# Two-layer hybrid transformer with forgetting attention, retention heads and gated FFN

A Trainium2 kernel in Tile, and a series of changes to it. Each change is traced through the code, then its result is given.

The kernel keeps the residual as eight `h` tiles and runs one list of steps, `plan`, built by `layer` for both layers. Each dense job loads a weight tile `raw`, splits it into `whi` and `wlo`, and accumulates three matmuls per 128-row step and column range in PSUM. Attention and retention steps are placed among the dense steps by `merge`, so that PE has work while DVE and Activation handle softmax, rotary and gating. Pools give each tag a fixed number of slots, and Tile makes the waits between engines. PE runs in the order of the code through `manual_schedule`, while the other engines may be reordered.

## The inputs

The reference program's inputs, by name, type and shape:

~~~text
x: float32 [1, 512, 1024]
meta_tokens: float32 [16, 1024]
attn_norm: float32 [2, 1024]
w_in: float32 [2, 1024, 3592]
b_fgate: float32 [2, 8]
ret_gn: float32 [2, 512]
w_out: float32 [2, 1024, 1024]
ffn_norm: float32 [2, 1024]
w_gate: float32 [2, 1024, 2816]
w_up: float32 [2, 1024, 2816]
w_down: float32 [2, 2816, 1024]
final_norm: float32 [1024]
~~~

## The kernel

This version passes the check below.

~~~python
import math
from contextlib import ExitStack
import numpy as np
import concourse.bass as bass
import concourse.tile as tile
from concourse import mybir
from concourse._compat import with_exitstack
F32 = mybir.dt.float32
F32R = mybir.dt.float32r
AF = mybir.ActivationFunctionType
ALU = mybir.AluOpType
D = 1024
NK = D // 128
SEQ = 512
META = 16
T = SEQ + META
DEPTH = 2
FH = 8
FP = FH // 2
RH = 4
DFF = 2816
NF = DFF // 128
ROUNDS = ((0, 8), (8, 16), (16, 22))
EPS = 1e-6
NBLK = SEQ // 128
PAD = 128 - META
TP = PAD + T
GAMMA = tuple(1.0 - 2.0 ** (-5 - h) for h in range(RH))
NEG = -1.0e30
HALF = T // 2
@with_exitstack
def hybrid_kernel(ctx, tc, x_t, w_in, w_fl, w_out, w_gate, w_up, w_down, vecs, b_fg, rope, decay, mask, ident, out_t):
    nc = tc.nc
    const = ctx.enter_context(tc.tile_pool(name="const", bufs=1))
    state = ctx.enter_context(tc.tile_pool(name="state", bufs=1))
    wp = ctx.enter_context(tc.tile_pool(name="wp", bufs=2))
    att = ctx.enter_context(tc.tile_pool(name="att", bufs=1))
    tmp = ctx.enter_context(tc.tile_pool(name="tmp", bufs=2))
    psd = ctx.enter_context(tc.tile_pool(name="psd", bufs=2, space=bass.MemoryType.PSUM))
    psa = ctx.enter_context(tc.tile_pool(name="psa", bufs=4, space=bass.MemoryType.PSUM))
    h = [state.tile([128, T], F32, name=f"h{k}") for k in range(NK)]
    idt = const.tile([128, 128], F32, name="idt")
    nc.gpsimd.dma_start(idt, ident)
    msk = const.tile([128, 128], F32, name="msk")
    nc.gpsimd.dma_start(msk, mask)
    vec = const.tile([128, vecs.shape[1]], F32, name="vec")
    nc.sync.dma_start(vec, vecs)
    bfg = const.tile([FH, DEPTH], F32, name="bfg")
    nc.gpsimd.dma_start(bfg, b_fg)
    ones = const.tile([128, 128], F32R, name="ones")
    nc.vector.memset(ones.bitcast(F32), 1.0)
    epsc = const.tile([128, 1], F32, name="epsc")
    nc.vector.memset(epsc, EPS)
    onec = const.tile([128, 1], F32, name="onec")
    nc.vector.memset(onec, 1.0)
    p_tiles = [state.tile([128, TP], F32, name=f"p{i}") for i in range(4)]
    pm_tiles = [state.tile([META, 128], F32, name=f"pm{i}") for i in range(2)]
    vt_tiles = [state.tile([128, TP], F32, name=f"vt{i}") for i in range(1)]
    for t in vt_tiles + pm_tiles + p_tiles:
        nc.vector.memset(t, 0.0)
    rot = {"p": 0, "pm": 0, "vt": 0}
    def take(lst, key):
        t = lst[rot[key] % len(lst)]
        rot[key] += 1
        return t
    def sv(t, real, p0=0, p1=128):
        if real:
            return t[p0:p1, META:T]
        return t[p0:p1, 0:T].rearrange("p (a b) -> p a b", a=2)
    def pv(ps, real, p0=0, p1=128):
        if real:
            return ps[p0:p1, 0, 0:SEQ]
        return ps[p0:p1, :, 0:HALF]
    def pieces(real):
        if real:
            return [(META, T)]
        return [(0, HALF), (HALF, T)]
    def vcol(c):
        return vec[:, c:c + 1]
    def split(hi, lo, src):
        nc.scalar.copy(hi, src)
        nc.vector.tensor_sub(lo, src, hi.bitcast(F32))
    jobs = []
    def fetch(j):
        job = jobs[j]
        if "raw" not in job:
            n = job["src"].shape[1]
            job["raw"] = wp.tile([128, NK, 128], F32, name="raw", tag="raw", bufs=3)
            for c0 in range(0, n, 4 if j == 0 else n):
                c1 = min(n, c0 + (4 if j == 0 else n))
                nc.sync.dma_start(job["raw"][:, c0:c1], job["src"][:, c0:c1])
    def convert(j):
        if j >= len(jobs) or "w" in jobs[j]:
            return
        job = jobs[j]
        fetch(j)
        n = job["src"].shape[1]
        hi = wp.tile([128, NK, 128], F32R, name="whi", tag="whi")
        lo = wp.tile([128, NK, 128], F32R, name="wlo", tag="wlo")
        sub = nc.gpsimd.tensor_sub if job["pool"] else nc.vector.tensor_sub
        for c0 in range(0, n, 4):
            c1 = min(n, c0 + 4)
            nc.scalar.copy(hi[:, c0:c1], job["raw"][:, c0:c1])
            sub(lo[:, c0:c1], job["raw"][:, c0:c1], hi[:, c0:c1].bitcast(F32))
        job["w"] = (hi, lo)
    def dense_steps(src, parts, pool=False, banks=False):
        j = len(jobs)
        jobs.append({"src": src, "pool": pool})
        def chunk(k0, k, n, xs, cols, ps, done):
            def go():
                convert(j)
                if k + k0 == 0:
                    convert(j + 1)
                if k == 0:
                    t = [psum_a() for _ in cols] if banks else psum()
                    ps.append(t)
                    ps.append(t if banks else [t[:, b] for b in range(2)])
                hi, lo = jobs[j]["w"]
                xh, xl = xs(k)
                for i, (w, x) in enumerate(((hi, xh), (hi, xl), (lo, xh))):
                    for b, (c0, c1) in enumerate(cols):
                        nc.tensor.matmul(ps[1][b][:, 0:c1 - c0], w[:, k0 + k, :], x[:, c0:c1],
                                         start=(k == 0 and i == 0), stop=(k == n - 1 and i == 2))
                if k == n - 1:
                    done(ps[0])
            return go
        steps = []
        for k0, xs, n, cols, done in parts:
            ps = []
            steps += [chunk(k0, k, n, xs, cols, ps, done) for k in range(n)]
        return steps
    def run(steps):
        for f in steps:
            f()
    def spread(steps, a, b):
        d = (b - a) / max(len(steps) - 1, 1)
        return [(a + i * d, f) for i, f in enumerate(steps)]
    def merge(base, *placed):
        todo = sorted((p for group in placed for p in group), key=lambda p: p[0])
        out = []
        for i, f in enumerate(base):
            while todo and todo[0][0] <= i:
                out.append(todo.pop(0)[1])
            out.append(f)
        return out + [f for _, f in todo]
    def psum():
        return psd.tile([128, 2, 512], F32, name="psd", tag="psd")
    def psum_a():
        return psa.tile([128, 512], F32, name="psa", tag="psa")
    tags = {"tq": ("w", 5), "xsw": ("w", 5), "sq": ("w", 5), "sd": ("w", 5), "ol": ("w", 5), "z": ("w", 5),
            "z2": ("w", 5), "sqh": ("w", 5), "sql": ("w", 5), "r": ("w", 5),
            "mixt": ("mixt", 1), "vr": ("vr", 1), "d": ("d", 2), "sg": ("sg", 1), "R": ("R", 1), "nwt": ("nwt", 1), "ss": ("nwt", 1)}
    def tt(name, dt=F32):
        tag, bufs = tags[name]
        return tmp.tile([128, T], dt, name=name, tag=tag, bufs=bufs)
    def at(tag, dt=F32R, shape=(128, T), bufs=None):
        return att.tile(list(shape), dt, name=tag, tag=tag, bufs=bufs)
    def col_parts(src, cols):
        c_all = slice(cols[0][0], cols[-1][1])
        sh = tt("sqh", F32R)
        sl = tt("sql", F32R)
        split(sh[:, c_all], sl[:, c_all], src[:, c_all])
        return sh, sl
    def col_rstd(parts, n, cols, rname):
        c_all = slice(cols[0][0], cols[-1][1])
        views = [psum_a()[:, 0:c1 - c0] for c0, c1 in cols]
        for i, s in enumerate(parts):
            for v, (c0, c1) in zip(views, cols):
                nc.tensor.matmul(v, ones, s[:, c0:c1], start=(i == 0), stop=(i == 1))
        r = tt(rname)
        a = tt("nwt")
        for v, (c0, c1) in zip(views, cols):
            nc.scalar.activation(r[:, c0:c1], v, AF.Ln, bias=epsc, scale=1.0 / n)
        nc.scalar.activation(r[:, c_all], r[:, c_all], AF.Exp, scale=-0.5)
        nc.vector.tensor_mul(a[:, c_all], r[:, c_all], r[:, c_all])
        for v, (c0, c1) in zip(views, cols):
            nc.vector.scalar_tensor_tensor(a[:, c0:c1], v, n * EPS, a[:, c0:c1], ALU.add, ALU.mult)
        nc.vector.scalar_tensor_tensor(r[:, c_all], a[:, c_all], 3.0 * n, r[:, c_all], ALU.subtract, ALU.mult)
        return r
    RSC = -1.0 / (2.0 * D)
    FULL = ((0, HALF), (HALF, T))
    REAL = ((META, T),)
    def scale_split(st, gcol, cols):
        c = slice(cols[0][0], cols[-1][1])
        st["x"] = []
        for k in range(NK):
            xh = state.tile([128, T], F32R, name=f"xh{k}", tag=f"xh{k}")
            xl = state.tile([128, T], F32R, name=f"xl{k}", tag=f"xl{k}")
            g = vcol(gcol + k)
            nc.scalar.activation(xh[:, c], h[k][:, c], AF.Copy, scale=g)
            nc.vector.scalar_tensor_tensor(xl[:, c], h[k][:, c], g, xh[:, c].bitcast(F32),
                                           ALU.mult, ALU.subtract)
            st["x"].append((xh, xl))
    def squares(st, cols):
        c = slice(cols[0][0], cols[-1][1])
        acc = tt("ss")
        for k in range(NK):
            if k == 0:
                nc.scalar.activation(acc[:, c], h[0][:, c], AF.Square)
            else:
                sq = tt("sq")
                nc.scalar.activation(sq[:, c], h[k][:, c], AF.Square)
                nc.vector.tensor_add(acc[:, c], acc[:, c], sq[:, c])
        st["parts"] = col_parts(acc, cols)
    def rstd(st, cols, rname="R"):
        st["R"] = col_rstd(st["parts"], D, cols, rname)
    FTAGS = [(f"mxh{i}", f"mxl{i}") for i in range(4)] + [("qs0", "qs1"), ("kh0", "kh1"), ("kl0", "kl1"),
                                                          ("rqh", "rql")]
    def f_tile(i):
        return at(FTAGS[i][0]), at(FTAGS[i][1])
    V_ATTN, V_FFN, V_FIN, V_GN = 0, 2 * NK, 4 * NK, 5 * NK
    ROWS = ((0, 64), (64, 128))
    def forget_gates(l, st):
        wfr = wp.tile([128, NK, FH], F32, name="wfr", tag="wfr", bufs=1)
        nc.sync.dma_start(wfr, w_fl[l])
        wf = at("pth", shape=(128, NK, 128))
        nc.gpsimd.memset(wf.bitcast(F32), 0.0)
        split(wf[:, :, 0:FH], wf[:, :, 32:32 + FH], wfr)
        psf = [psum_a() for _ in FULL]
        for i in range(2 * NK):
            k, part = i // 2, i % 2
            for ps, (c0, c1) in zip(psf, FULL):
                nc.tensor.matmul(ps[:, 0:c1 - c0], wf[:, k, :], st["x"][k][part][:, c0:c1],
                                 start=(i == 0), stop=(i == 2 * NK - 1))
        z = tt("z")[0:FH]
        z2 = tt("z2")[0:FH]
        for ps, (c0, c1) in zip(psf, FULL):
            nc.scalar.copy(z2[:, c0:c1], ps[32:32 + FH, 0:c1 - c0])
            nc.vector.tensor_add(z[:, c0:c1], ps[0:FH, 0:c1 - c0], z2[:, c0:c1])
        st["z"] = z
    def forget_sums(l, st):
        z = st["z"]
        z2 = tt("z2")[0:FH]
        nbfg = tmp.tile([FH, 1], F32, name="nbfg", tag="nbfg")
        nc.vector.tensor_scalar_mul(nbfg, bfg[:, l:l + 1], -1.0)
        nc.vector.scalar_tensor_tensor(z, z, RSC, st["R"][0:FH, :], ALU.mult, ALU.mult)
        nc.scalar.activation(z2, z, AF.Abs, bias=bfg[:, l:l + 1])
        nc.scalar.activation(z2, z2, AF.Exp, scale=-1.0)
        nc.scalar.activation(z2, z2, AF.Ln, bias=onec[0:FH])
        nc.scalar.activation(z, z, AF.Relu, scale=-1.0, bias=nbfg)
        nc.vector.tensor_add(z, z, z2)
        nc.vector.tensor_tensor_scan(z2, z, z, 0.0, ALU.add, ALU.max)
        st["cdr"] = tc.dram_tile([FH, T], F32, name=f"cdr{l}")
        nc.sync.dma_start(st["cdr"], z2)
    def silu(t, last=False):
        nc.scalar.activation(t, t, AF.Silu)
        if last:
            tc.keep_in_program_order(nc.scalar.preload_act_table_set("natural_log_exp_and_others"))
    def transpose_into(src, offs, parts=128, width=128):
        out = []
        for j0 in range(0, len(offs), 4):
            grp = offs[j0:j0 + 4]
            ps = psum_a()
            for j, o in enumerate(grp):
                nc.tensor.transpose(ps[:, 128 * j:128 * j + parts], src[:, o:o + width], idt[0:parts, 0:parts])
            out.append((j0, len(grp), ps[:, 0:128 * len(grp)].rearrange("p (j q) -> p j q", j=len(grp))))
        return out
    def fox_dense(l, g, ly, real, st):
        QC = REAL if real else FULL
        def q_done(ps):
            tq = tt("tq")
            nc.vector.scalar_tensor_tensor(sv(tq, real), pv(ps, real), RSC / 8.0, sv(ly["R"], real), ALU.mult, ALU.mult)
            st["q"] = []
            for s in range(2):
                t = at(f"qs{s}")
                a0, a1 = ROWS[s]
                b0, b1 = ROWS[1 - s]
                nc.scalar.copy(sv(t, real, a0, a1), sv(tq, real, a0, a1))
                nc.vector.tensor_sub(sv(t, real, b0, b1), sv(tq, real, a0, a1), sv(t, real, a0, a1).bitcast(F32))
                st["q"].append(t)
        def k_done(ps):
            tk = tt("tq")
            nc.vector.scalar_tensor_tensor(sv(tk, False), pv(ps, False), RSC, sv(ly["R"], False), ALU.mult, ALU.mult)
            st["k"] = []
            for s in range(2):
                kh = at(f"kh{s}")
                kl = at(f"kl{s}")
                a0, a1 = ROWS[s]
                for b0, b1 in (ROWS[s], ROWS[1 - s]):
                    nc.scalar.copy(kh[b0:b1, :], tk[a0:a1, :])
                    nc.vector.tensor_sub(kl[b0:b1, :], tk[a0:a1, :], kh[a0:a1, :].bitcast(F32))
                st["k"].append((kh, kl))
        def v_done(ps):
            vt = take(vt_tiles, "vt")
            for t, (c0, c1) in zip(ps, FULL):
                nc.vector.scalar_tensor_tensor(vt[:, PAD + c0:PAD + c1], t[:, 0:c1 - c0], RSC, ly["R"][:, c0:c1],
                                               ALU.mult, ALU.mult)
            st["vt"] = vt
        return [dense_steps(w_in[l, 3 * g + i], [(0, lambda k: ly["x"][k], NK, c, f)], l + g > 0 or i == 2, i == 2)
                for i, (c, f) in enumerate(((QC, q_done), (FULL, k_done), (FULL, v_done)))]
    def fox_steps(g, st, ly, real):
        blocks = list(range(0 if real else -1, NBLK))
        todo = [(s, b) for s in range(2) for b in blocks]
        info = {}
        def values():
            st["v"] = [at(f"vv{s}", shape=(128, 5, 128)) for s in range(2)]
            for j0, n, p3 in transpose_into(st["vt"], [128 * j for j in range(5)]):
                for s in range(2):
                    v = st["v"][s][:, j0:j0 + n]
                    a0, a1 = ROWS[s]
                    b0, b1 = ROWS[1 - s]
                    nc.scalar.copy(v[:, :, a0:a1], p3[:, :, a0:a1])
                    nc.vector.tensor_sub(v[:, :, b0:b1], p3[:, :, a0:a1], v[:, :, a0:a1].bitcast(F32))
            st["mt"] = tt("mixt")
        def span(b):
            nq = META if b < 0 else 128
            nk = META if b < 0 else META + 128 * (b + 1)
            return nq, nk, (0 if b < 0 else META + 128 * b)
        def scores(s, b):
            nq, nk, q0 = span(b)
            if b == blocks[0]:
                bc = at("bc", F32, bufs=2)
                hd = 2 * g + s
                nc.sync.dma_start(bc, ly["cdr"][hd:hd + 1, :].partition_broadcast(128))
                st["bc"] = bc
            bc = st["bc"]
            segs = FULL if nk == T else ((0, nk),)
            pt = take(pm_tiles, "pm") if b < 0 else take(p_tiles, "p")
            mins = []
            for c0, c1 in segs:
                sc = psum_a()
                for i, kk in enumerate(st["k"][s]):
                    nc.tensor.matmul(sc[:, 0:c1 - c0], st["q"][s][:, q0:q0 + 128], kk[:, c0:c1],
                                     start=(i == 0), stop=(i == 1))
                if c1 == nk:
                    diag = sc[0:nq, c1 - c0 - nq:c1 - c0]
                    nc.vector.tensor_add(diag, diag, msk[0:nq, 0:nq])
                nm = tmp.tile([128, 1], F32, name="nmax", tag="nmax", bufs=6)
                nc.vector.tensor_tensor_reduce(pt[:, PAD + c0:PAD + c1], sc[0:nq, 0:c1 - c0], bc[0:nq, c0:c1],
                                               -1.0, 3.0e38, ALU.add, ALU.min, nm[0:nq])
                mins.append(nm)
            nmax = mins[0]
            if len(mins) > 1:
                nc.vector.tensor_tensor(nmax, mins[0], mins[1], ALU.min)
            rsum = tmp.tile([128, 1], F32, name="rsum", tag="rsum", bufs=4)
            pr = pt[:, PAD:PAD + nk]
            nc.scalar.activation(pr, pr, AF.Exp, bias=nmax[0:nq], scale=-1.0, accum_out=rsum[0:nq])
            nc.vector.reciprocal(rsum[0:nq], rsum[0:nq])
            nc.vector.tensor_scalar_mul(pr, pr, rsum[0:nq])
            info[s, b] = pt
        def turn(s, b):
            nq, nk, q0 = span(b)
            if b == blocks[0]:
                st["pt"] = (at("pth", shape=(128, 5, T)), at("ptl", shape=(128, 5, T)))
            pth, ptl = st["pt"]
            for j0, n, p3 in transpose_into(info[s, b], [128 * j for j in range(b + 2)], nq):
                split(pth[:, j0:j0 + n, q0:q0 + nq], ptl[:, j0:j0 + n, q0:q0 + nq], p3[:, :, 0:nq])
        def product(s):
            mt, v, pt = st["mt"], st["v"][s], st["pt"]
            a0, a1 = ROWS[s]
            b0, b1 = ROWS[1 - s]
            ol = tt("ol")
            if not real:
                po = psum_a()
                for i, pp in enumerate(pt):
                    nc.tensor.matmul(po[:, 0:META], v[:, 0, :], pp[:, 0, 0:META], start=(i == 0), stop=(i == 1))
                nc.scalar.copy(ol[a0:a1, 0:META], po[b0:b1, 0:META])
                nc.vector.tensor_add(mt[a0:a1, 0:META], po[a0:a1, 0:META], ol[a0:a1, 0:META])
            po = psum_a()
            for j in range(5):
                c0 = max(0, 128 * (j - 1))
                for i, pp in enumerate(pt):
                    nc.tensor.matmul(po[:, c0:SEQ], v[:, j, :], pp[:, j, META + c0:T],
                                     start=(j == 0 and i == 0), stop=(j == 4 and i == 1))
            nc.scalar.copy(ol[a0:a1, META:T], po[b0:b1, :])
            nc.vector.tensor_add(mt[a0:a1, META:T], po[a0:a1, :], ol[a0:a1, META:T])
            if s == 1:
                mh, ml = f_tile(2 * (g % 2))
                split(sv(mh, real), sv(ml, real), sv(mt, real))
                st["mix"] = (mh, ml)
        steps = []
        n = len(todo)
        lag = 3
        for i in range(n + lag):
            if i < n:
                steps.append(lambda a=todo[i]: scores(*a))
            if i == 1:
                steps.append(values)
            if i >= lag:
                s, b = todo[i - lag]
                if s == 1 and b == blocks[0]:
                    steps.append(lambda: product(0))
                steps.append(lambda a=(s, b): turn(*a))
        steps.append(lambda: product(1))
        cut = len(steps) - lag - 1
        return steps[:cut], steps[cut:]
    KOFF = (0, 128, 256, 384, T - 128)
    def ret_dense(l, hd, ly, real, st, which):
        QC = REAL if real else FULL
        def rope_done(nm, rl):
            def go(ps):
                xsw = tt("xsw")
                nc.scalar.copy(sv(xsw, rl, 0, 64), pv(ps, rl, 64, 128))
                nc.scalar.copy(sv(xsw, rl, 64, 128), pv(ps, rl, 0, 64))
                nc.vector.tensor_mul(sv(xsw, rl), sv(xsw, rl), sv(ly["sr"], rl))
                t1 = tt("tq")
                nc.vector.tensor_mul(sv(t1, rl), pv(ps, rl), sv(ly["cr"], rl))
                nc.vector.tensor_add(sv(t1, rl), sv(t1, rl), sv(xsw, rl))
                th = at(nm + "h")
                tl = at(nm + "l")
                split(sv(th, rl), sv(tl, rl), sv(t1, rl))
                st[nm] = (th, tl)
            return go
        def v_done(ps):
            vr = tt("vr")
            nc.vector.scalar_tensor_tensor(sv(vr, False), pv(ps, False), RSC, sv(ly["R"], False), ALU.mult, ALU.mult)
            st["vr"] = vr
        def g_done(ps):
            sg = tt("sg")
            nc.vector.scalar_tensor_tensor(sv(sg, real), pv(ps, real), RSC, sv(ly["R"], real), ALU.mult, ALU.mult)
            silu(sv(sg, real), True)
            st["sg"] = sg
        base = 3 * FP + 4 * hd
        job = {"q": (0, QC, rope_done("rq", real)), "k": (1, FULL, rope_done("rk", False)),
               "v": (2, FULL, v_done), "g": (3, QC, g_done)}
        return sum([dense_steps(w_in[l, base + job[c][0]], [(0, lambda k: ly["x"][k], NK, job[c][1], job[c][2])], True)
                    for c in which], [])
    def ret_steps(l, hd, st, real):
        QC = REAL if real else FULL
        qlo = META if real else 0
        kept = {}
        def values():
            vh = at("rvh", shape=(128, 5, 128))
            vl = at("rvl", shape=(128, 5, 128))
            vc = at("vc", F32, shape=(128, 5, 128))
            mean = tmp.tile([128, 5, 1], F32, name="mean", tag="mean")
            for j0, n, p3 in transpose_into(st["vr"], KOFF):
                mn = mean[:, j0:j0 + n]
                nc.vector.tensor_reduce(mn, p3, axis=mybir.AxisListType.X, op=ALU.add)
                nc.vector.tensor_scalar_mul(mn, mn, 1.0 / 128.0)
                nc.vector.tensor_sub(vc[:, j0:j0 + n], p3, mn.to_broadcast([128, n, 128]))
            split(vh, vl, vc)
            st["rv"] = (vh, vl)
        def q_start(j):
            return max(qlo, KOFF[j] if j < 4 else SEQ)
        def scores(grp):
            if grp[0] == 0:
                dec = at("dec", F32, (128, T + META), 1)
                nc.gpsimd.dma_start(dec, decay[hd])
                st["dec"] = dec
            dec = st["dec"]
            (qh, ql), (kh, kl) = st["rq"], st["rk"]
            sd = tt("sd")
            used = 0
            ps = None
            reads = []
            for j in grp:
                q0 = q_start(j)
                d0 = T if j == 4 else q0 - KOFF[j]
                n = T - q0
                for c0, c1 in (((0, HALF), (HALF, n)) if n > 512 else ((0, n),)):
                    if ps is None or n > 512:
                        ps = psum_a()
                    off = used if len(grp) > 1 else 0
                    sc = ps[:, off:off + c1 - c0]
                    ko = KOFF[j]
                    for i, (a, b) in enumerate(((kh, qh), (kh, ql), (kl, qh))):
                        nc.tensor.matmul(sc, a[:, ko:ko + 128], b[:, q0 + c0:q0 + c1], start=(i == 0), stop=(i == 2))
                    reads.append((slice(used + c0, used + c1), sc, slice(d0 + c0, d0 + c1)))
                kept[j] = (used, grp[0])
                used += n
            for o, sc, dd in reads:
                nc.vector.tensor_mul(sd[:, o], sc, dec[:, dd])
            sh = at("rsh", bufs=2)
            sl = at("rsl", bufs=2)
            split(sh[:, 0:used], sl[:, 0:used], sd[:, 0:used])
            kept["t", grp[0]] = (sh, sl)
        def product(grp):
            vh, vl = st["rv"]
            if grp[0] == 0:
                st["po"] = psum_a()
                st["d"] = tt("d")
            po, d = st["po"], st["d"]
            for j in grp:
                used, g0 = kept[j]
                sh, sl = kept["t", g0]
                q0 = q_start(j)
                qa = max(q0, META)
                for i, (a, b) in enumerate(((vh, sh), (vh, sl), (vl, sh))):
                    nc.tensor.matmul(po[:, qa - META:SEQ], a[:, j, :], b[:, used + qa - q0:used + T - q0],
                                     start=(j == 0 and i == 0), stop=(j == 4 and i == 2))
                if j == 0 and not real:
                    pm = psum_a()
                    for i, (a, b) in enumerate(((vh, sh), (vh, sl), (vl, sh))):
                        nc.tensor.matmul(pm[:, 0:META], a[:, 0, :], b[:, 0:META], start=(i == 0), stop=(i == 2))
                    nc.scalar.copy(d[:, 0:META], pm[:, 0:META])
                if j == 4:
                    nc.scalar.copy(d[:, META:T], po)
                    sq = tt("sq")
                    nc.scalar.activation(sv(sq, real), sv(d, real), AF.Square)
                    st["parts"] = col_parts(sq, QC)
        def head_norm():
            d = st["d"]
            r = col_rstd(st["parts"], 128, QC, "r")
            gn = tmp.tile([128, 1], F32, name="gn", tag="gn")
            nc.vector.tensor_scalar_mul(gn, vcol(V_GN + l * RH + hd), -1.0 / 256.0)
            nc.vector.scalar_tensor_tensor(sv(d, real), sv(d, real), gn, sv(r, real), ALU.mult, ALU.mult)
        def gate():
            d, sg = st["d"], st["sg"]
            nc.vector.tensor_mul(sv(d, real), sv(d, real), sv(sg, real))
            mh, ml = f_tile(2 * (hd % 2) + 1)
            split(sv(mh, real), sv(ml, real), sv(d, real))
            st["mix"] = (mh, ml)
        G = ((0,), (1,), (2, 3, 4))
        return [values] + [lambda g=g: scores(g) for g in G] + [lambda g=g: product(g) for g in G] + [head_norm, gate]
    def add_h(m, real):
        def go(ps):
            nc.vector.tensor_add(sv(h[m], real), pv(ps, real), sv(h[m], real))
        return go
    def out_proj(l, rnd, mix, real):
        cols = REAL if real else FULL
        xs = lambda k: mix[k]["mix"]
        return sum([dense_steps(w_out[l, rnd, m2], [(4 * s, xs, 4, cols, add_h(2 * m2 + s, real)) for s in range(2)],
                                True) for m2 in range(NK // 2)], [])
    def ffn(l, st, real, last):
        QC = REAL if real else FULL
        xs = lambda k: st["x"][k]
        sgs, acts = {}, {}
        def g_done(f):
            def go(ps):
                sg = tt("sg")
                nc.vector.scalar_tensor_tensor(sv(sg, real), pv(ps, real), RSC, sv(st["R"], real), ALU.mult, ALU.mult)
                silu(sv(sg, real), f == NF - 1)
                sgs[f] = sg
            return go
        def u_done(f, f0):
            def go(ps):
                u = tt("tq")
                nc.vector.scalar_tensor_tensor(sv(u, real), pv(ps, real), RSC, sv(st["R"], real), ALU.mult, ALU.mult)
                nc.vector.tensor_mul(sv(u, real), sv(u, real), sv(sgs[f], real))
                fh, fl = f_tile(f - f0)
                split(sv(fh, real), sv(fl, real), sv(u, real))
                acts[f] = (fh, fl)
            return go
        def add_part(m, c0, c1):
            def go(ps):
                nc.vector.tensor_add(h[m][:, c0:c1], ps[:, 0, 0:c1 - c0], h[m][:, c0:c1])
            return go
        steps = []
        for f0, f1 in ROUNDS:
            for f in range(f0, f1):
                steps += dense_steps(w_gate[l, f], [(0, xs, NK, QC, g_done(f))])
                steps += dense_steps(w_up[l, f], [(0, xs, NK, QC, u_done(f, f0))])
            act = lambda k, f0=f0: acts[f0 + k]
            down = [w_down[l, m, :, f0:f1] for m in range(NK)]
            if last and f1 == NF:
                halves = ((META, META + SEQ // 2), (META + SEQ // 2, T))
                n = f1 - f0
                rnd = []
                for c0, c1 in halves:
                    for m in range(NK):
                        rnd += dense_steps(down[m], [(0, act, n, ((c0, c1),), add_part(m, c0, c1))], m % 2 == 0)
                first = rnd[:2 * n]
                rnd[:2 * n] = first[:n - 1] + first[n:2 * n - 1] + [first[n - 1], first[2 * n - 1]]
                fin = [{}, {}]
                places = []
                for i, late in ((0, 8), (1, 0)):
                    def sums(i=i):
                        squares(fin[i], halves[i:i + 1])
                    def out(i=i):
                        scaled(fin[i], *halves[i])
                        final(fin[i], *halves[i])
                    end = (i + 1) * NK * n
                    places += [(end, sums), (end + late, out)]
                steps += merge(rnd, places)
            else:
                for m in range(NK):
                    steps += dense_steps(down[m], [(0, act, f1 - f0, QC, add_h(m, real))])
        return steps
    gf = const.tile([128, NK], F32, name="gf")
    nc.vector.tensor_scalar_mul(gf, vec[:, V_FIN:V_FIN + NK], RSC)
    def final(st, c0, c1):
        rstd(st, ((c0, c1),), "r")
        for k in range(NK):
            y = st["y"][k][:, c0:c1]
            mul = nc.gpsimd.tensor_mul if k % 3 == 2 else nc.vector.tensor_mul
            mul(y, y, st["R"][:, c0:c1])
            eng = nc.sync if k % 2 else nc.scalar
            eng.dma_start(out_t[k, :, c0 - META:c1 - META], y)
    def scaled(st, c0, c1):
        st["y"] = []
        for k in range(NK):
            y = state.tile([128, T], F32, name=f"y{k}", tag=f"xh{k}")
            nc.scalar.activation(y[:, c0:c1], h[k][:, c0:c1], AF.Copy, scale=gf[:, k:k + 1])
            st["y"].append(y)
    def layer(l):
        real = l == DEPTH - 1
        QC = REAL if real else FULL
        ly, ff = {}, {}
        fox = [{} for _ in range(FP)]
        ret = [{} for _ in range(RH)]
        def ropes():
            for i, n in enumerate(("cr", "sr")):
                t = at(n, F32)
                nc.gpsimd.dma_start(t, rope[i])
                nc.vector.scalar_tensor_tensor(t, t, RSC, ly["R"], ALU.mult, ALU.mult)
                ly[n] = t
        def fd(g):
            return fox_dense(l, g, ly, real, fox[g])
        def rd(hd, which):
            return ret_dense(l, hd, ly, real, ret[hd], which)
        mixes = [[fox[0], ret[0], fox[1], ret[1]], [fox[2], ret[2], fox[3], ret[3]]]
        fs = [fox_steps(g, fox[g], ly, real) for g in range(FP)]
        rs = [ret_steps(l, hd, ret[hd], real) for hd in range(RH)]
        plan = []
        def start():
            if l == 0:
                fetch(0)
                for k in range(NK):
                    nc.sync.dma_start(h[k], x_t[k])
                    if k == 0:
                        fetch(1)
            scale_split(ly, V_ATTN + l * NK, FULL)
            squares(ly, FULL)
        def start_ffn():
            scale_split(ff, V_FFN + l * NK, QC)
            squares(ff, QC)
        q, k, v = fd(0)
        qk = [f for pair in zip(q, k) for f in pair]
        stats = [lambda: rstd(ly, FULL)]
        gates = [lambda: forget_gates(l, ly)]
        sums = [lambda: forget_sums(l, ly)]
        plan = [start]
        if l == 0:
            plan += qk[:-2] + gates + stats + sums + qk[-2:]
        else:
            plan += qk[:6] + stats + gates + sums + qk[6:]
        plan += v + [ropes]
        def ret_places(hd, at_values, at_scores, at_norm, at_gate):
            f = rs[hd]
            return ([(at_values, f[0])] + spread(f[1:4], at_scores, at_scores + 4) +
                    spread(f[4:7], max(at_scores, at_values - 4) + 5, max(at_scores, at_values - 4) + 9) + [(at_norm, f[7]), (at_gate, f[8])])
        for g in range(2):
            main, rest = fs[g]
            plan += merge(rd(g, "vqkg") + sum(fd(g + 1), []),
                          spread(main, 8 if g == 0 else 1, 31), spread(rest, 33, 39),
                          ret_places(g, 13, 33.5, 47.5, 48))
        main, rest = fs[2]
        op = out_proj(l, 0, mixes[0], real)
        op[:8] = op[0:3] + op[4:7] + [op[3], op[7]]
        plan += merge(op + sum(fd(3), []), spread(main, 1, 31), spread(rest, 33, 39))
        main, rest = fs[3]
        base = rd(2, "qkv") + rd(3, "qkv") + rd(2, "g") + rd(3, "g")
        op = out_proj(l, 1, mixes[1], real)
        base += op[0:3] + op[4:7]
        plan += merge(base, spread(main, 1, 46), spread(rest, 48, 56),
                      ret_places(2, 27, 22, 37, 57), ret_places(3, 51.5, 45.5, 61, 64.5))
        plan += [op[3], op[7]] + op[8:]
        up = ffn(l, ff, real, real)
        plan += [start_ffn] + up[:7] + [lambda: rstd(ff, QC)] + up[7:]
        return plan
    plan = [f for l in range(DEPTH) for f in layer(l)]
    nc.scalar.preload_act_table_set("natural_log_exp_and_others")
    with tc.manual_schedule(engines={mybir.EngineType.PE}):
        run(plan)
def _tables():
    inv = (np.float32(10000.0) ** (-np.arange(0, 128, 2, dtype=np.float32) / np.float32(128))).astype(np.float32)
    ang = np.arange(T, dtype=np.float32)[None, :] * inv[:, None]
    cos, sin = np.cos(ang), np.sin(ang)
    rope = np.stack([np.concatenate([cos, cos], 0), np.concatenate([-sin, sin], 0)]).astype(np.float32)
    decay = np.zeros((RH, 128, T + META), np.float64)
    k = np.arange(128)[:, None]
    q = np.arange(T)[None, :]
    for hd in range(RH):
        lg = math.log(GAMMA[hd])
        decay[hd, :, :T] = np.where(q >= k, np.exp(np.maximum(q - k, 0) * lg), 0.0)
        kk = T - 128 + k
        qq = SEQ + np.arange(META)[None, :]
        decay[hd, :, T:] = np.where((qq >= kk) & (kk >= SEQ), np.exp(np.maximum(qq - kk, 0) * lg), 0.0)
    decay = (decay * 128.0 ** -0.5).astype(np.float32)
    mask = np.where(np.arange(128)[None, :] <= np.arange(128)[:, None], 0.0, NEG).astype(np.float32)
    return rope, decay, mask, np.eye(128, dtype=np.float32)
def kernel(x, meta_tokens, attn_norm, w_in, b_fgate, ret_gn, w_out, ffn_norm, w_gate, w_up, w_down, final_norm):
    import concourse.bacc as bacc
    from concourse.bass_utils import run_bass_kernel_spmd
    a = {n: np.asarray(v) for n, v in locals().items()
         if n in ("x", "meta_tokens", "attn_norm", "w_in", "b_fgate", "ret_gn", "w_out", "ffn_norm",
                  "w_gate", "w_up", "w_down", "final_norm")}
    x_t = np.concatenate([a["meta_tokens"], a["x"][0]], 0).T.reshape(NK, 128, T)
    wi = a["w_in"]
    cols = []
    for p in range(FP):
        for o in (0, 512, 1024):
            cols.append(np.arange(o + 128 * p, o + 128 * p + 128))
    for hd in range(RH):
        for o in (1544, 2056, 2568, 3080):
            cols.append(np.arange(o + 128 * hd, o + 128 * hd + 128))
    cols = np.concatenate(cols)
    def tiles(w):
        n = w.shape[2] // 128
        return w.reshape(DEPTH, w.shape[1] // 128, 128, n, 128).transpose(0, 3, 2, 1, 4)
    def col(v):
        return v.reshape(-1, 128).T
    rope, decay, mask, ident = _tables()
    order = [0, 4, 1, 5, 2, 6, 3, 7]
    wo = a["w_out"].reshape(DEPTH, 8, 128, D)[:, order].reshape(DEPTH, 2, 4, 128, 4, 2, 128).transpose(0, 1, 4, 3, 5, 2, 6).reshape(DEPTH, 2, 4, 128, 8, 128)
    ins = {
        "x_t": x_t,
        "w_in": tiles(wi[:, :, cols]),
        "w_fl": wi[:, :, 1536:1544].reshape(DEPTH, NK, 128, FH).transpose(0, 2, 1, 3),
        "w_out": wo,
        "w_gate": tiles(a["w_gate"]),
        "w_up": tiles(a["w_up"]),
        "w_down": tiles(a["w_down"]),
        "vecs": np.concatenate([col(a["attn_norm"]), col(a["ffn_norm"]), col(a["final_norm"]), col(a["ret_gn"])], 1),
        "b_fg": a["b_fgate"].T,
        "rope": rope,
        "decay": decay,
        "mask": mask,
        "ident": ident,
    }
    nc = bacc.Bacc("TRN2", target_bir_lowering=False, num_devices=1)
    arrays, args = {}, []
    for n, v in ins.items():
        v = np.ascontiguousarray(v)
        arrays[n] = v
        args.append(nc.dram_tensor(n, v.shape, mybir.dt.from_np(v.dtype), kind="ExternalInput").ap())
    args.append(nc.dram_tensor("out_t", (NK, 128, SEQ), F32, kind="ExternalOutput").ap())
    with tile.TileContext(nc) as tc:
        hybrid_kernel(tc, *args)
    r = run_bass_kernel_spmd(nc, [arrays], core_ids=[0])
    o = r.results[0]["out_t"]
    return np.ascontiguousarray(o.reshape(D, SEQ).T).reshape(1, SEQ, D)
~~~

## The check

Each version is built for the chip and then run in the instruction-level simulator with its race detector on. The run must end, and the outputs must be finite and agree with the reference within bounds. A version can fail by a data race (a PSUM bank conflict among them), a semaphore race, a deadlock, NaN or inf, wrong values, a read of memory that it has not written, or a refusal by the build. The simulator fills memory that was never written with NaN and refuses most reads of bytes that still belong to an earlier tile. Tile gives a tile its slot at its first write; tiles of one tag take their slots in the order in which the code first writes them, while other ready work may be reordered; a deadlock over slots is found when the kernel is built.

## Change 1, to the kernel above

~~~diff
--- before.py
+++ after.py
@@ -89,8 +89,8 @@
             for c0 in range(0, n, 4 if j == 0 else n):
                 c1 = min(n, c0 + (4 if j == 0 else n))
                 nc.sync.dma_start(job["raw"][:, c0:c1], job["src"][:, c0:c1])
-    def convert(j):
-        if j >= len(jobs) or "w" in jobs[j]:
+    def convert(j, upto=NK):
+        if j >= len(jobs):
             return
         job = jobs[j]
         fetch(j)
~~~

`convert` gains an unused `upto` argument and loses its early return for jobs that already hold `"w"`, so every call takes new `whi` and `wlo` tiles and splits `raw` again. Two things are to be checked: whether `raw` of a job still belongs to it at every repeated `convert`, and whether the two slots of `whi` and `wlo` can serve the repeated tiles with `q` and `k` steps interleaved.

`raw` has 3 slots, and `fetch` gives each job one `raw` tile, in job order. Job j + 3 is fetched in the first step of job j + 2. Two jobs alternate only where `q` and `k` are zipped, with `v` after both, and in the first two `down` jobs of the last FFN round, with the third after both. Every `convert(j)` therefore stands ahead of the fetch that wants job j's slot, and `raw` still holds job j's weights at each repeat.

Each step calls `convert(j)` and then takes `jobs[j]["w"]`, so its matmuls read the pair split in that very step. A pair made ahead by `convert(j + 1)` is replaced before any matmul reads it. With 2 slots per tag, a new `whi` or `wlo` finds a slot at the latest when all tiles two or more splits back are released. Those tiles have only matmuls of earlier steps, `q` and `k` alternating or not, and they come earlier in PE's fixed order. Every slot wait ends, and each repeated split writes the same values from the same `raw`.

Verdict: it passes the check.

Result: the version passed the check.

## Change 2, to the kernel above

~~~diff
--- before.py
+++ after.py
@@ -109,8 +109,6 @@
         def chunk(k0, k, n, xs, cols, ps, done):
             def go():
                 convert(j)
-                if k + k0 == 0:
-                    convert(j + 1)
                 if k == 0:
                     t = [psum_a() for _ in cols] if banks else psum()
                     ps.append(t)
~~~

The call `convert(j + 1)` at a job's first step is removed, so each job is split only by its own `convert(j)`. Two things are to be checked: whether every job's `raw`, `whi` and `wlo` are written before its first matmul reads them, and whether the slots of `raw`, `whi` and `wlo` come free in the new order of first writes where two jobs' steps interleave.

Every `go` begins with `convert(j)`, ahead of `hi, lo = jobs[j]["w"]`. At a job's first step this call fetches all n blocks of `raw`, unless `start` already has, and splits them in pieces of 4 into `hi` and `lo`; later steps return at `"w" in jobs[j]`. The matmuls index `w[:, k0 + k, :]`, and `k0 + k` stays below n: 8 for most jobs, also for the two 4-step parts of `out_proj`, and 6 for the `down` jobs of the last FFN round. Writes precede reads, and Tile adds the waits.

`whi` and `wlo` have 2 slots each, `raw` has 3. `q` and `k` alternate in both layers, so jobs 0 and 1 hold both slots; job 2, `v`, is first split after `qk[-2:]`. In the last FFN round two `down` jobs alternate, and the third starts after `first[2 * n - 1]`. Elsewhere one job ends before the next begins. A first write therefore needs a slot whose matmuls all stand earlier in PE's order. `fetch(0)` and `fetch(1)` in `start` only take the first two `raw` slots early. No wait points forward.

Verdict: it passes the check.

Result: the version passed the check.

## Change 3, to the kernel above

~~~diff
--- before.py
+++ after.py
@@ -422,14 +422,16 @@
         def values():
             vh = at("rvh", shape=(128, 5, 128))
             vl = at("rvl", shape=(128, 5, 128))
-            vc = at("vc", F32, shape=(128, 5, 128))
             mean = tmp.tile([128, 5, 1], F32, name="mean", tag="mean")
             for j0, n, p3 in transpose_into(st["vr"], KOFF):
                 mn = mean[:, j0:j0 + n]
                 nc.vector.tensor_reduce(mn, p3, axis=mybir.AxisListType.X, op=ALU.add)
-                nc.vector.tensor_scalar_mul(mn, mn, 1.0 / 128.0)
-                nc.vector.tensor_sub(vc[:, j0:j0 + n], p3, mn.to_broadcast([128, n, 128]))
-            split(vh, vl, vc)
+                nc.vector.tensor_scalar_mul(mn, mn, -1.0 / 128.0)
+                for j in range(n):
+                    nc.scalar.activation(vh[:, j0 + j], p3[:, j], AF.Identity, bias=mn[:, j])
+                for j in range(n):
+                    nc.vector.scalar_tensor_tensor(vl[:, j0 + j], p3[:, j], mn[:, j], vh[:, j0 + j].bitcast(F32),
+                                                   ALU.add, ALU.subtract)
             st["rv"] = (vh, vl)
         def q_start(j):
             return max(qlo, KOFF[j] if j < 4 else SEQ)
~~~

In the retention `values`, the `vc` tile is dropped: `vh` is now written from PSUM by an Identity activation with the negated mean as bias, and `vl` by one vector instruction per block. Two things are to be checked: whether `mn[:, j]` gives each block its own per-partition negated mean as bias and scalar, and whether `vl` equals `p3` plus `mn` minus the rounded `vh`.

`mean` is `[128, 5, 1]`, and `transpose_into` yields groups of 4 and 1 blocks, so `mn` is `[128, n, 1]` and `mn[:, j]` is `[128, 1]`. After the transpose a partition is one token and the free axis its 128 channels; `tensor_reduce` over X sums them, and `-1.0 / 128.0` makes the negated mean. Each block thus gets one value per partition as bias and as scalar.

The activation writes `p3 + mn`, rounded to the F32R of `vh`. `scalar_tensor_tensor` computes `(p3 + mn) - vh` with `ALU.add, ALU.subtract`, so `vl` is the part that rounding left out, which `split` took from `vc`. One tensor input, `p3`, lies in PSUM, and the other in SBUF; the Trainium skill, "PSUM — Partial Sum Buffer", allows VectorE one PSUM tensor and does not count pointer scalars. Each `vl` block reads the `vh` block written before it, and Tile serialises Activation and DVE on the shared bank. `vc` has no other reader, and all 5 blocks of `vh` and `vl` are written. The PSUM tile is now held until the slots of `rvh` and `rvl` are free; their last readers, the products of the head before, stand earlier in `plan`.

Verdict: it passes the check.

Result: the version passed the check.

## Change 4, on top of change 3

~~~diff
--- before.py
+++ after.py
@@ -89,28 +89,30 @@
             for c0 in range(0, n, 4 if j == 0 else n):
                 c1 = min(n, c0 + (4 if j == 0 else n))
                 nc.sync.dma_start(job["raw"][:, c0:c1], job["src"][:, c0:c1])
-    def convert(j):
-        if j >= len(jobs) or "w" in jobs[j]:
+    def convert(j, upto=NK):
+        if j >= len(jobs):
             return
         job = jobs[j]
         fetch(j)
         n = job["src"].shape[1]
-        hi = wp.tile([128, NK, 128], F32R, name="whi", tag="whi")
-        lo = wp.tile([128, NK, 128], F32R, name="wlo", tag="wlo")
+        if "w" not in job:
+            job["w"] = (wp.tile([128, NK, 128], F32R, name="whi", tag="whi"),
+                        wp.tile([128, NK, 128], F32R, name="wlo", tag="wlo"))
+            job["split"] = 0
+        hi, lo = job["w"]
         sub = nc.gpsimd.tensor_sub if job["pool"] else nc.vector.tensor_sub
-        for c0 in range(0, n, 4):
+        while job["split"] < min(n, upto):
+            c0 = job["split"]
             c1 = min(n, c0 + 4)
             nc.scalar.copy(hi[:, c0:c1], job["raw"][:, c0:c1])
             sub(lo[:, c0:c1], job["raw"][:, c0:c1], hi[:, c0:c1].bitcast(F32))
-        job["w"] = (hi, lo)
-    def dense_steps(src, parts, pool=False, banks=False):
+            job["split"] = c1
+    def dense_steps(src, parts, pool=False, banks=False, ahead=(1, 4)):
         j = len(jobs)
         jobs.append({"src": src, "pool": pool})
         def chunk(k0, k, n, xs, cols, ps, done):
             def go():
                 convert(j)
-                if k + k0 == 0:
-                    convert(j + 1)
                 if k == 0:
                     t = [psum_a() for _ in cols] if banks else psum()
                     ps.append(t)
@@ -123,6 +125,9 @@
                                          start=(k == 0 and i == 0), stop=(k == n - 1 and i == 2))
                 if k == n - 1:
                     done(ps[0])
+                for half, at_step in enumerate(ahead):
+                    if k0 + k == at_step:
+                        convert(j + 1, 4 * half + 4)
             return go
         steps = []
         for k0, xs, n, cols, done in parts:
@@ -286,7 +291,9 @@
                 nc.vector.scalar_tensor_tensor(vt[:, PAD + c0:PAD + c1], t[:, 0:c1 - c0], RSC, ly["R"][:, c0:c1],
                                                ALU.mult, ALU.mult)
             st["vt"] = vt
-        return [dense_steps(w_in[l, 3 * g + i], [(0, lambda k: ly["x"][k], NK, c, f)], l + g > 0 or i == 2, i == 2)
+        first = l + g == 0
+        return [dense_steps(w_in[l, 3 * g + i], [(0, lambda k: ly["x"][k], NK, c, f)], not first or i == 2, i == 2,
+                            ((), (7, 7))[i] if first and i < 2 else (1, 4))
                 for i, (c, f) in enumerate(((QC, q_done), (FULL, k_done), (FULL, v_done)))]
     def fox_steps(g, st, ly, real):
         blocks = list(range(0 if real else -1, NBLK))
@@ -317,6 +324,7 @@
             segs = FULL if nk == T else ((0, nk),)
             pt = take(pm_tiles, "pm") if b < 0 else take(p_tiles, "p")
             mins = []
+            normalise()
             for c0, c1 in segs:
                 sc = psum_a()
                 for i, kk in enumerate(st["k"][s]):
@@ -335,14 +343,20 @@
             rsum = tmp.tile([128, 1], F32, name="rsum", tag="rsum", bufs=4)
             pr = pt[:, PAD:PAD + nk]
             nc.scalar.activation(pr, pr, AF.Exp, bias=nmax[0:nq], scale=-1.0, accum_out=rsum[0:nq])
-            nc.vector.reciprocal(rsum[0:nq], rsum[0:nq])
-            nc.vector.tensor_scalar_mul(pr, pr, rsum[0:nq])
             info[s, b] = pt
+            info["open"] = (pr, rsum[0:nq])
+        def normalise():
+            if "open" in info:
+                pr, rs = info.pop("open")
+                nc.vector.reciprocal(rs, rs)
+                nc.vector.tensor_scalar_mul(pr, pr, rs)
         def turn(s, b):
             nq, nk, q0 = span(b)
             if b == blocks[0]:
                 st["pt"] = (at("pth", shape=(128, 5, T)), at("ptl", shape=(128, 5, T)))
             pth, ptl = st["pt"]
+            if (s, b) == todo[-2]:
+                normalise()
             for j0, n, p3 in transpose_into(info[s, b], [128 * j for j in range(b + 2)], nq):
                 split(pth[:, j0:j0 + n, q0:q0 + nq], ptl[:, j0:j0 + n, q0:q0 + nq], p3[:, :, 0:nq])
         def product(s):
@@ -626,17 +640,16 @@
         if l == 0:
             plan += qk[:-2] + gates + stats + sums + qk[-2:]
         else:
-            plan += qk[:6] + stats + gates + sums + qk[6:]
+            plan += q[:7] + stats + q[7:] + gates + sums + k
         plan += v + [ropes]
-        def ret_places(hd, at_values, at_scores, at_norm, at_gate):
+        def ret_places(hd, *places):
             f = rs[hd]
-            return ([(at_values, f[0])] + spread(f[1:4], at_scores, at_scores + 4) +
-                    spread(f[4:7], max(at_scores, at_values - 4) + 5, max(at_scores, at_values - 4) + 9) + [(at_norm, f[7]), (at_gate, f[8])])
+            return list(zip(places, (f[0], f[1], f[2], f[4], f[3], f[5], f[6], f[7], f[8])))
         for g in range(2):
             main, rest = fs[g]
             plan += merge(rd(g, "vqkg") + sum(fd(g + 1), []),
                           spread(main, 8 if g == 0 else 1, 31), spread(rest, 33, 39),
-                          ret_places(g, 13, 33.5, 47.5, 48))
+                          ret_places(g, 13, 33.5, 35.5, 37.5, 39, 40.5, 43, 47.5, 48))
         main, rest = fs[2]
         op = out_proj(l, 0, mixes[0], real)
         op[:8] = op[0:3] + op[4:7] + [op[3], op[7]]
@@ -646,14 +659,15 @@
         op = out_proj(l, 1, mixes[1], real)
         base += op[0:3] + op[4:7]
         plan += merge(base, spread(main, 1, 46), spread(rest, 48, 56),
-                      ret_places(2, 27, 22, 37, 57), ret_places(3, 51.5, 45.5, 61, 64.5))
+                      ret_places(2, 26.5, 22, 24, 30.5, 32, 34, 36.5, 41, 57),
+                      ret_places(3, 51, 45.5, 47.5, 55, 56, 58, 60.5, 65, 65))
         plan += [op[3], op[7]] + op[8:]
         up = ffn(l, ff, real, real)
         plan += [start_ffn] + up[:7] + [lambda: rstd(ff, QC)] + up[7:]
         return plan
     plan = [f for l in range(DEPTH) for f in layer(l)]
     nc.scalar.preload_act_table_set("natural_log_exp_and_others")
-    with tc.manual_schedule(engines={mybir.EngineType.PE}):
+    with tc.manual_schedule(engines={mybir.EngineType.PE, mybir.EngineType.DVE, mybir.EngineType.Activation}):
         run(plan)
 def _tables():
     inv = (np.float32(10000.0) ** (-np.arange(0, 128, 2, dtype=np.float32) / np.float32(128))).astype(np.float32)
~~~

Weights are split in halves at chosen steps, softmax normalisation is deferred, the retention steps are placed singly, and DVE and Activation join PE in `manual_schedule`. Two things are to be checked: whether every slot wait under the three fixed orders is released by work that does not stand behind it, and whether `normalise` scales every `pt` before `turn` transposes it.

`whi` and `wlo` have 2 slots. In layer 0 `q` and `k` alternate around `gates`; `ahead` is `()` for `q` and `(7, 7)` for `k`, so `v` is split only after the last matmul of `q`. Layer 1 ends `q` before `k`. For `rsh` and `rsl`, 2 slots each, `f[4]`, `product((0,))`, comes before `f[3]`, the third `scores`. Two first writes do precede a later read of their slot's holder. Head 3's `rqh`, at base step 31, waits for head 2's third `scores` at 32. In the last FFN round the second job's step 1 splits a third job while the first job's step 5 is pending. In both, PE reaches that read through operands written earlier, so no circle forms.

`scores` number i calls `normalise` for block i − 1, and `turn` trails by `lag = 3`, so each block is scaled before its transpose. The last block has no later `scores`; `turn` of `todo[-2]` calls `normalise` instead, one `turn` earlier. `info.pop("open")` prevents a second scaling.

Verdict: it passes the check.

Result: the version passed the check.

## Change 5, on top of change 4

~~~diff
--- before.py
+++ after.py
@@ -436,16 +436,14 @@
         def values():
             vh = at("rvh", shape=(128, 5, 128))
             vl = at("rvl", shape=(128, 5, 128))
+            vc = at("vc", F32, shape=(128, 5, 128))
             mean = tmp.tile([128, 5, 1], F32, name="mean", tag="mean")
             for j0, n, p3 in transpose_into(st["vr"], KOFF):
                 mn = mean[:, j0:j0 + n]
                 nc.vector.tensor_reduce(mn, p3, axis=mybir.AxisListType.X, op=ALU.add)
-                nc.vector.tensor_scalar_mul(mn, mn, -1.0 / 128.0)
-                for j in range(n):
-                    nc.scalar.activation(vh[:, j0 + j], p3[:, j], AF.Identity, bias=mn[:, j])
-                for j in range(n):
-                    nc.vector.scalar_tensor_tensor(vl[:, j0 + j], p3[:, j], mn[:, j], vh[:, j0 + j].bitcast(F32),
-                                                   ALU.add, ALU.subtract)
+                nc.vector.tensor_scalar_mul(mn, mn, 1.0 / 128.0)
+                nc.vector.tensor_sub(vc[:, j0:j0 + n], p3, mn.to_broadcast([128, n, 128]))
+            split(vh, vl, vc)
             st["rv"] = (vh, vl)
         def q_start(j):
             return max(qlo, KOFF[j] if j < 4 else SEQ)
@@ -642,14 +640,15 @@
         else:
             plan += q[:7] + stats + q[7:] + gates + sums + k
         plan += v + [ropes]
-        def ret_places(hd, *places):
+        def ret_places(hd, at_values, at_scores, at_norm, at_gate):
             f = rs[hd]
-            return list(zip(places, (f[0], f[1], f[2], f[4], f[3], f[5], f[6], f[7], f[8])))
+            return ([(at_values, f[0])] + spread(f[1:4], at_scores, at_scores + 4) +
+                    spread(f[4:7], max(at_scores, at_values - 4) + 5, max(at_scores, at_values - 4) + 9) + [(at_norm, f[7]), (at_gate, f[8])])
         for g in range(2):
             main, rest = fs[g]
             plan += merge(rd(g, "vqkg") + sum(fd(g + 1), []),
                           spread(main, 8 if g == 0 else 1, 31), spread(rest, 33, 39),
-                          ret_places(g, 13, 33.5, 35.5, 37.5, 39, 40.5, 43, 47.5, 48))
+                          ret_places(g, 13, 33.5, 47.5, 48))
         main, rest = fs[2]
         op = out_proj(l, 0, mixes[0], real)
         op[:8] = op[0:3] + op[4:7] + [op[3], op[7]]
@@ -659,8 +658,7 @@
         op = out_proj(l, 1, mixes[1], real)
         base += op[0:3] + op[4:7]
         plan += merge(base, spread(main, 1, 46), spread(rest, 48, 56),
-                      ret_places(2, 26.5, 22, 24, 30.5, 32, 34, 36.5, 41, 57),
-                      ret_places(3, 51, 45.5, 47.5, 55, 56, 58, 60.5, 65, 65))
+                      ret_places(2, 27, 22, 37, 57), ret_places(3, 51.5, 45.5, 61, 64.5))
         plan += [op[3], op[7]] + op[8:]
         up = ffn(l, ff, real, real)
         plan += [start_ffn] + up[:7] + [lambda: rstd(ff, QC)] + up[7:]
~~~

The retention `values` returns to the `vc` form and `ret_places` to its spread placement, while PE, DVE and Activation all stay in `manual_schedule`. Two things are to be checked: whether the third `scores` group can get its `rsh` and `rsl` slots, two per tag, under the fixed engine orders, and whether `vc` is completely written before `split` reads it into `vh` and `vl`.

`rsh` and `rsl` have 2 slots each, and every `scores` group takes one of each. For head 2 of layer 0, `ret_places(2, 27, 22, 37, 57)` puts the three `scores` at 22, 24 and 26, `values` at 27 and the products from `max(22, 23) + 5` = 28. Groups `(0,)` and `(1,)` fill both slots. At 26 Activation's `nc.scalar.copy(hi, src)` for the third group waits for an `rsh` slot, which `product((0,))` is the first to release.

Activation keeps code order, so the copy into `vh` in `values` stands behind that wait. PE's `product((0,))` reads `vh`. PE waits for Activation and Activation for PE. Heads 0 and 1 have `values` at 13, ahead of their `scores`, so head 2 meets this first. The splits that would release `raw` stand behind the same copy, so its 3 slots stay held.

`vc` is sound: groups of 4 and 1 blocks write all 5 before `split` reads them. The circle over `rsh` deadlocks the build.

Verdict: it deadlocks.

Result: the version deadlocked.

~~~text
DeadlockException: Deadlock detected!
Tile cr_8413 (needed by I-8414, InstDMACopy from kernel.py::609) is waiting for a slot of tag 'cr' (without tag= or offset=, a tile's tag is its name) of pool 'att' (bufs=1); all of that tag's slots are held by cr_464.
Tile sr_8416 (needed by I-8417, InstDMACopy from kernel.py::609) is waiting for a slot of tag 'sr' (without tag= or offset=, a tile's tag is its name) of pool 'att' (bufs=1); all of that tag's slots are held by sr_467.
Tile raw_3524 (needed by I-3525, InstDMACopy from kernel.py::91) is waiting for a slot of tag 'raw' (without tag= or offset=, a tile's tag is its name) of pool 'wp' (bufs=3); all of that tag's slots are held by raw_3118, raw_3279, raw_3411.
[cut]
~~~

## Change 6, to the kernel above

~~~diff
--- before.py
+++ after.py
@@ -317,6 +317,7 @@
             segs = FULL if nk == T else ((0, nk),)
             pt = take(pm_tiles, "pm") if b < 0 else take(p_tiles, "p")
             mins = []
+            normalise()
             for c0, c1 in segs:
                 sc = psum_a()
                 for i, kk in enumerate(st["k"][s]):
@@ -335,9 +336,13 @@
             rsum = tmp.tile([128, 1], F32, name="rsum", tag="rsum", bufs=4)
             pr = pt[:, PAD:PAD + nk]
             nc.scalar.activation(pr, pr, AF.Exp, bias=nmax[0:nq], scale=-1.0, accum_out=rsum[0:nq])
-            nc.vector.reciprocal(rsum[0:nq], rsum[0:nq])
-            nc.vector.tensor_scalar_mul(pr, pr, rsum[0:nq])
             info[s, b] = pt
+            info["open"] = (pr, rsum[0:nq])
+        def normalise():
+            if "open" in info:
+                pr, rs = info.pop("open")
+                nc.vector.reciprocal(rs, rs)
+                nc.vector.tensor_scalar_mul(pr, pr, rs)
         def turn(s, b):
             nq, nk, q0 = span(b)
             if b == blocks[0]:
~~~

The reciprocal and multiply that normalise a score block move out of the end of `scores` into `normalise`, which the next `scores` call runs. Two things are to be checked: whether the last block of `todo` is normalised before its `turn`, and whether the `rsum` and `pt` kept in `info["open"]` still belong to the earlier block when `normalise` uses them.

`todo` ends with `(1, 3)`, and `info = {}` is new for each `fox_steps`. Call number i of `scores` normalises block i − 1, and `turn` trails by `lag = 3`, so all blocks but the last are scaled in time. The last `scores` sets `info["open"]`, and after it come only `turn` steps and products, none of which calls `normalise`. `turn(1, 3)` therefore transposes bare exponentials. The largest of a row is exp(0) = 1, so each row is too large by its sum, `rsum`. Nothing later divides by it: `product` feeds `mix`, and `add_h` adds it to the residual.

For the earlier blocks `rsum` has 4 slots and is used one `scores` later, and `take` rotates 4 `p_tiles`, or hands out a `pm` tile, so the next `scores` writes another `pt`. Those scalings hit the right tiles.

The fault is confined to block 3 of the second head of each pair, in both layers. It covers tokens `META + 384` to `T`, so output rows 384 to 511 come out wrong.

Verdict: it gives wrong values.

Result: the version gave wrong values.

~~~text
output 0 (1, 512, 1024): relative error 2.991e-01 (under 2e-2 is asked for); farthest at (0, 418, 912): 7.318849086761475 for -1.2921446561813354
~~~
